# A change to a kernel

A Trainium2 kernel in raw Bass. Each change is traced through the code before it is run; then its result is given, and at the end why.

## The inputs

From the reference program:

~~~python
D_MODEL = 1024
BATCH = 1
SEQ = 512
DEPTH = 1
CHUNK = 64
HEAD_DIM = 64
ROPE_THETA = 10000.0
EPS = 1e-6
MAX_POS_OFFSET = 4096
SWA_Q_HEADS = 8
SWA_KV_HEADS = 2
SWA_WINDOW = 128
SWA_WINDOW_CHUNKS = SWA_WINDOW // CHUNK
SWA_Q_W = SWA_Q_HEADS * HEAD_DIM
SWA_KV_W = SWA_KV_HEADS * HEAD_DIM
SB_HEADS = 8
SB_W = SB_HEADS * HEAD_DIM
SB_QBLOCK = 128
IN_SPLITS = (SWA_Q_W, SWA_KV_W, SWA_KV_W, SB_W, SB_W, SB_W, D_MODEL, D_MODEL)
IN_W = sum(IN_SPLITS)
PEER_HEADS = 8
PEER_NKEYS = 128
PEER_EXPERTS = PEER_NKEYS * PEER_NKEYS
PEER_TOPK = 16
PEER_DKEY = 256
PEER_HALF = PEER_DKEY // 2
PEER_TOKEN_BLOCK = 128
N_MOD = 6
kernel_name = 'hybrid_swa_stickbreak_peer_block'
_drawn_inputs = setup_inputs
def setup_inputs(seed: int = 0) -> dict:
    key = jax.random.key(seed)
    ks = jax.random.split(key, 18)
    f32 = jnp.float32
    D = D_MODEL
    x = jax.random.normal(ks[0], (BATCH, SEQ, D), f32)
    c = jax.random.normal(ks[1], (BATCH, D), f32)
    offs = jax.random.randint(ks[2], (BATCH, 1), 0, MAX_POS_OFFSET, dtype=jnp.int32)
    positions = offs + jnp.arange(SEQ, dtype=jnp.int32)[None, :]
    norm1_g = 1.0 + 0.02 * jax.random.normal(ks[3], (DEPTH, D), f32)
    norm2_g = 1.0 + 0.02 * jax.random.normal(ks[4], (DEPTH, D), f32)
    final_g = 1.0 + 0.02 * jax.random.normal(ks[5], (D,), f32)
    w_ada = jax.random.normal(ks[6], (DEPTH, D, N_MOD * D), f32) * D ** -0.5
    b_ada = 0.02 * jax.random.normal(ks[7], (DEPTH, N_MOD * D), f32)
    w_in = jax.random.normal(ks[8], (DEPTH, D, IN_W), f32) * D ** -0.5
    sinks = 0.5 * jax.random.normal(ks[9], (DEPTH, SWA_Q_HEADS), f32)
    w_up_swa = jax.random.normal(ks[10], (DEPTH, SWA_Q_W, D), f32) * SWA_Q_W ** -0.5
    w_up_sb = jax.random.normal(ks[11], (DEPTH, SB_W, D), f32) * SB_W ** -0.5
    w_out = jax.random.normal(ks[12], (DEPTH, D, D), f32) * D ** -0.5
    w_query = jax.random.normal(ks[13], (DEPTH, D, PEER_HEADS * PEER_DKEY), f32) * D ** -0.5
    sub_keys = jax.random.normal(ks[14], (DEPTH, PEER_HEADS, 2, PEER_NKEYS, PEER_HALF), f32) * PEER_HALF ** -0.5
    expert_u = jax.random.normal(ks[15], (DEPTH, PEER_EXPERTS, D), f32) * D ** -0.5
    expert_v = 0.5 * jax.random.normal(ks[16], (DEPTH, PEER_EXPERTS, D), f32)
    return {'x': x, 'c': c, 'positions': positions, 'norm1_g': norm1_g, 'norm2_g': norm2_g,
            'final_g': final_g, 'w_ada': w_ada, 'b_ada': b_ada, 'w_in': w_in, 'sinks': sinks,
            'w_up_swa': w_up_swa, 'w_up_sb': w_up_sb, 'w_out': w_out, 'w_query': w_query,
            'sub_keys': sub_keys, 'expert_u': expert_u, 'expert_v': expert_v}
def setup_inputs(seed=0):
    import zlib
    import numpy as np
    out = dict(_drawn_inputs(seed))
    spreads = {}
    factors = {'norm1_g': 3.198, 'final_g': 2.694, 'sinks': 64.0, 'norm2_g': 4.296}
    for name, (base, spread) in spreads.items():
        noise = np.random.default_rng([zlib.crc32(name.encode()), seed]).standard_normal(out[name].shape)
        drawn = base * np.exp(spread * noise) if base else spread * noise
        out[name] = __import__('jax').numpy.asarray(drawn.astype(out[name].dtype))
    for name, factor in factors.items():
        out[name] = (out[name] * factor).astype(out[name].dtype)
    return out
~~~

## The kernel

This version passes the check below. Parts that the changes do not touch are left out, as marked.

~~~python
from contextlib import ExitStack
import numpy as np
import concourse.bass as bass
from concourse import mybir
P = 128
T = 512
D = 1024
TT = T // P
DC = D // P
NMOD = 6
HD = 64
PAIRS = 4
HEADS = 8
TOPK = 16
NK = 128
RING = 4
EARLY = 12
WITH_G = T // 8
ADA = (5, 5, 1, 1)
FREE = 1
EPS = 1e-6
BIG = -1e30
LOWEST = -3.0e38
MAGIC = 12582912.0
TWO_PI = 2 * np.pi
C1 = 6.28125
C2 = float(np.float32(1935.0 * 2.0 ** -20))
C3 = float(TWO_PI - C1 - C2)
ALU = mybir.AluOpType
ACT = mybir.ActivationFunctionType
F32 = mybir.dt.float32
F32R = mybir.dt.float32r
U32 = mybir.dt.uint32
I32 = mybir.dt.int32
AX = mybir.AxisListType
(K_ID, K_ONE, K_NTRI, K_NONE, K_SBM, K_CAUS, K_ROT, K_IOTA, K_NEVER, K_SWA, K_INV, K_END) = (
    0, 128, 256, 384, 512, 640, 768, 896, 1024, 1152, 1408, 1409)
S_C, S_G1, S_G2, S_GF, S_B, S_SINK, S_END = 0, 8, 16, 24, 32, 80, 88
class Steps:
    def __init__(self, engine, sem):
        self.engine, self.sem, self.n, self.at = engine, sem, 0, 0
    def __call__(self, instruction, apart=False):
        instruction.then_inc(self.sem, 1)
        self.n += 1
        if apart:
            self.wait_apart(self.sem, self.at + self.n)
        else:
            self.engine.wait_ge(self.sem, self.at + self.n)
    def wait_apart(self, sem, value):
        self.engine.wait_ge(sem, value)
        self.engine.memset(self.pad, 0.0)
    def enter(self, i, per_turn):
        self.before, self.per = self.n, per_turn
        self.at, self.n = i * per_turn + self.before, 0
    def leave(self, turns):
        assert self.n == self.per, (self.n, self.per)
        self.at, self.n = 0, self.before + turns * self.per
def row(a, i):
    return a[bass.ds(i, 1), :, :].rearrange("a p n -> p (a n)")
def build(nc, xT, small, consts, pos, w_ada, w_kava, w_pair, w_gate, w_up, w_out, w_qry, skT, euT, ev, outT):
    with ExitStack() as ctx:
        def sb(name, shape, dt=F32):
            return ctx.enter_context(nc.sbuf_tensor(name, shape, dt))
        def sem(name):
            return ctx.enter_context(nc.semaphore(name))
        ps = [ctx.enter_context(nc.psum_tensor(f"bank{n}", [P, 512], F32)) for n in range(8)]
        gelu_dram = nc.dram_tensor("gelu_scratch", (NK, P, T), F32, kind="Internal").ap()
        gates_dram = nc.dram_tensor("gates_scratch", (NK, P, T), F32, kind="Internal").ap()
        cst = sb("cst", [P, K_END])
        sml = sb("sml", [P, S_END])
        x = sb("x", [P, DC, T])
        h = sb("h", [P, DC, T])
        mod = sb("mod", [P, NMOD * DC])
        mul1 = sb("mul1", [P, DC])
        mul2 = sb("mul2", [P, DC])
        cact = sb("cact", [P, DC])
        var = sb("var", [P, T])
        rstd = sb("rstd", [P, T])
        pad = sb("pad", [P, 1])
        ident = cst[:, K_ID:K_ID + P]
        ones = cst[:, K_ONE:K_ONE + P]
        def part(m, k=None):
            return mod[:, m * DC:(m + 1) * DC] if k is None else mod[:, m * DC + k:m * DC + k + 1]
        ARENA = 164 * 256
        arena_at = -(-nc.sbuf_base // 64) * 64
        arena = nc.alloc_sbuf_tensor_at("arena", [P, ARENA], F32, offset=arena_at)
        top = [0]
        def carve(*shape, split=None):
            n = int(np.prod(shape))
            if split:
# ... lines 91 to 100 left out
        ring = carve(4, 4096)
# ... lines 102 to 104 left out
        cosT = carve(T)
        sinT = carve(T)
# ... lines 107 to 125 left out
        ident_r = carve(P, split="ident_r")
        window_r = carve(256, split="window_r")
        never_r = carve(P, split="never_r")
        after_r = carve(P, split="after_r")
# ... lines 130 to 139 left out
        squares2 = yB[:, 2:4, :]
# ... lines 141 to 179 left out
        ar = carve(2, 2, T, split="a_split")
        assert top[0] <= top_k_at
        squares3 = wgt
        smalls_in, x_in, kava_in, pair_in, sk_in = map(sem, ("smalls_in", "x_in", "kava_in", "pair_in", "sk_in"))
        ring_in = [sem(f"ring_in{s}") for s in range(4)]
        ring_free = [sem(f"ring_free{s}") for s in range(4)]
        ada_ready, ada_summed = sem("ada_ready"), sem("ada_summed")
        hi_ready, h_split, u_hi, u_split, v_hi, v_split, a_split = map(sem, (
            "hi_ready", "h_split", "u_hi", "u_split", "v_hi", "v_split", "a_split"))
        cact_ready, mod_ready = sem("cact_ready"), sem("mod_ready")
        sq_ready, sq_summed, var_ready, root_ready, norm_part, h_ready = map(sem, (
            "sq_ready", "sq_summed", "var_ready", "root_ready", "norm_part", "h_ready"))
        dve_steps, act_steps = sem("dve_steps"), sem("act_steps")
        angle_ready, trig_ready = sem("angle_ready"), sem("trig_ready")
        proj_done, q_raw_ready, rot_done, rope_ready, evac_done = map(sem, (
            "proj_done", "q_raw_ready", "rot_done", "rope_ready", "evac_done"))
        va_done, va_ready = sem("va_done"), sem("va_ready")
        masks_ready, early_in, early_ready = sem("masks_ready"), sem("early_in"), sem("early_ready")
# ... lines 198 to 202 left out
        out_done, x_ready = sem("out_done"), sem("x_ready")
# ... lines 204 to 219 left out
        last_turn = (NK - EARLY) // RING - 1
        y_ready, y_out = sem("y_ready"), sem("y_out")
        def start(engine, *sems):
            for s in sems:
                engine.sem_inc(s, FREE)
# ... lines 225 to 274 left out
            def load_v(r, first):
                for e in range(RING):
                    n = r * RING + e
                    if not first:
                        sp.wait_ge(v_split, r * RING + (e + 1 - RING))
                    sp.dma_start(vt[:, e, :], row(ev, n)).then_inc(v_in[e], 16)
                    if not first:
                        sp.wait_ge(w_ready, r * RING + (e + 1 - RING))
                    sp.dma_start(gt[:, e, :], row(gates_dram, n)).then_inc(g_in[e], 16)
                    if first:
                        sp.wait_ge(e_out[e % 2], 16 * EARLY // 2 + FREE)
                    sp.dma_start(gl[:, e, :], row(gelu_dram, n)).then_inc(g_in[e], 16)
# ... lines 287 to 297 left out
        def _(pool):
            start(pool, *stage_free)
            pool.wait_ge(va_done, 1)
            with pool.Fori(0, PAIRS) as i:
                pool.wait_ge(proj_done, i * 4 + 1)
                pool.dma_start(pairw.rearrange("p k n -> p (k n)"), row(w_pair, i)).then_inc(pair_in, 16)
            with pool.Fori(0, T // 128) as q:
                for c in range(2):
                    for b in range(2):
                        pool.wait_ge(staged[b], q * 16 + (8 * c + 8) + FREE)
                    for i0 in range(0, NK, NK // 2):
                        pool.dma_start(gates_dram[i0:i0 + NK // 2, :, bass.ds(q * 128 + c * 64, 64)].rearrange("i j t -> j i t"),
                                       stages[c][:, i0:i0 + NK // 2, :]).then_inc(g_out[c], 16)
                    pool.wait_ge(g_out[c], q * 32 + 32)
                    pool.sem_inc(stage_free[c], 1)
        @block.tensor
        def _(pe):
            start(pe, gate_done, *hot_done, qry_done, score_done, s_done, v_done)
            def rms_sum(first, squares):
                for k in range(DC):
                    pe.wait_ge(sq_ready, first + k + 1)
                    pe.matmul(ps[7][:], ones, squares[:, k % 2, :], start=(k == 0), stop=(k == DC - 1)).then_inc(sq_summed, 1)
            def ada_sum(n, b, bank, col):
                pe.wait_ge(ada_ready, n + 1)
                for m in range(4):
                    last = pe.matmul(bank[:, bass.ds(col + m, 1)], adap[:, b, m * P:(m + 1) * P], ones[:, 0:1], start=True, stop=True)
                last.then_inc(ada_summed, 1)
            rms_sum(0, spl)
            for n in range(4):
                ada_sum(n, n % 2, ps[6], n * 4)
            pe.wait_ge(h_ready, DC)
            pe.wait_ge(kava_in, 16)
            for k in range(DC):
                last = pe.matmul(ps[0][:], kavaw[:, k, 0:P], h[:, k, :], start=(k == 0), stop=(k == DC - 1))
            last.then_inc(proj_done, 1)
            for t in range(TT):
                for k in range(DC):
# ... lines 335 to 337 left out
            pe.wait_ge(q_raw_ready, 1)
            pe.matmul(ps[4][:], cst[:, K_ROT:K_ROT + P], qraw, start=True, stop=True).then_inc(rot_done, 1)
            pe.wait_ge(va_ready, 1)
            pe.wait_ge(rope_ready, 1)
            pe.wait_ge(masks_ready, 1)
            with pe.Fori(0, PAIRS) as i:
                pe.wait_ge(pair_in, i * 16 + 16)
# ... lines 345 to 351 left out
                for t in range(TT):
                    for k in range(DC):
                        last = pe.matmul(ps[3][:, t * P:(t + 1) * P], h[:, k, t * P:(t + 1) * P], pairw[:, k, 3 * P:4 * P],
                                         start=(k == 0), stop=(k == DC - 1))
                last.then_inc(proj_done, 1)
                for a in range(2):
                    ada_sum(i * 2 + (4 + a), a, ps[7], i * 8 + 4 * a)
                pe.wait_ge(q_raw_ready, i + 2)
                pe.wait_ge(at_ready, i * 8 + FREE)
                pe.matmul(ps[4][:], cst[:, K_ROT:K_ROT + P], qraw, start=True, stop=True).then_inc(rot_done, 1)
                pe.wait_ge(evac_done, i * 3 + 3)
                pe.wait_ge(rope_ready, i + 2)
                for a in range(2):
# ... lines 365 to 438 left out
            for m in range(DC):
                if m % 4 == 0:
                    pe.wait_ge(ring_in[m // 4], 16 * ADA[m // 4] + 48 + 16)
                if m >= 2:
                    pe.wait_ge(x_ready, m - 1)
                w = ring[:, m // 4, (m % 4) * 1024:(m % 4 + 1) * 1024].rearrange("p (k n) -> p k n", k=DC)
                for k in range(DC):
                    last = pe.matmul(ps[m % 2][:], w[:, k, :], merged[:, k, :], start=(k == 0), stop=(k == DC - 1))
                last.then_inc(out_done, 1)
            rms_sum(DC, squares2)
            pe.wait_ge(h_ready, 2 * DC)
            pe.wait_ge(sk_in, 16)
            with pe.Fori(0, HEADS // 2) as r:
                for s in range(2):
                    pe.wait_ge(ring_in[2 + s], r * 16 + (16 * ADA[2 + s] + 48 + 16))
                    pe.wait_ge(qry_ready, r * 4 + s * 2 + FREE)
                    w = ring[:, 2 + s, 0:2048].rearrange("p (k n) -> p k n", k=DC)
# ... lines 456 to 465 left out
                        last.then_inc(score_done, 1)
                    pe.wait_ge(e_in[s], r * 16 + 16)
                    pe.wait_ge(gelu_ready, r * 2 + FREE)
                    for k in range(DC):
                        last = pe.matmul(ps[4 + s][:], ute[:, s, k * P:(k + 1) * P], h[:, k, :], start=(k == 0), stop=(k == DC - 1))
                    last.then_inc(s_done, 1)
            for n in range(HEADS, EARLY):
                pe.wait_ge(e_in[n % 2], n // 2 * 16 + 16)
                pe.wait_ge(gelu_ready, min(n - 1, HEADS) + FREE)
                for k in range(DC):
                    last = pe.matmul(ps[4 + n % 4][:], ute[:, n % 2, k * P:(k + 1) * P], h[:, k, :], start=(k == 0), stop=(k == DC - 1))
                last.then_inc(s_done, 1)
            pe.wait_ge(slots_ready, 3 * HEADS)
            pe.wait_ge(score_ready, 2 * HEADS + FREE)
            for f in range(3):
                for t in range(TT):
                    last = pe.transpose(ps[f][:, t * P:(t + 1) * P], slots[:, f, t, :], ident)
                last.then_inc(slotsT_done, 1)
            pe.wait_ge(slotsT_ready, 3)
            PASSES = ((0, 0), (1, 0), (0, 1))
            def scores(r, e):
                pe.wait_ge(u_split, r * RING + (e + 1))
                pe.wait_ge(gelu_ready, r * RING + (EARLY + e - 1) + FREE)
                for k in range(DC):
                    for q, (wp, xp) in enumerate(PASSES):
                        last = pe.matmul(ps[e % 2][:], us[:, e % 2, wp, k * P:(k + 1) * P], hs[:, xp, k, :],
                                         start=(k == 0 and q == 0), stop=(k == DC - 1 and q == 2))
                last.then_inc(s_done, 1)
# ... lines 494 to 503 left out
            with pe.Fori(WITH_G // RING, (NK - EARLY) // RING) as r:
                for e in range(RING):
                    scores(r, e)
            def values(r, e, first=False):
                pe.wait_ge(v_split, r * RING + (e + 1))
                pe.wait_ge(a_split, r * RING + (e + 1))
                for k in range(DC):
                    for q, (wp, xp) in enumerate(PASSES):
                        last = pe.matmul(ps[k][:], vs[:, e % 2, wp, k * P:(k + 1) * P], ar[:, e % 2, xp, :],
                                         start=(first and q == 0), stop=True, skip_group_check=True)
                last.then_inc(v_done, 1)
# ... lines 515 to 521 left out
        @block.scalar
        def _(sa):
            start(sa, at_ready, qry_ready, score_ready, gelu_ready, *staged, *e_out, *gelu_out)
            act_ = nc.scalar.activation
            def squares(first, dst):
                for k in range(DC):
                    if k >= 2:
                        sa.wait_ge(sq_summed, first + k - 1)
                    act_(dst[:, k % 2, :], x[:, k, :], ACT.Square).then_inc(sq_ready, 1)
            def root(n):
                sa.wait_ge(var_ready, n)
                act_(rstd[:], var[:], ACT.Sqrt).then_inc(root_ready, 1)
            def modulate(n, mul, shift):
                for k in range(DC):
                    sa.wait_ge(norm_part, n * DC + k + 1)
                    act_(h[:, k, :], h[:, k, :], ACT.Identity, scale=mul[:, k:k + 1], bias=part(shift, k)).then_inc(h_ready, 1)
            sa.wait_ge(smalls_in, 48)
            act_(cact[:], sml[:, S_C:S_C + DC], ACT.Silu).then_inc(cact_ready, 1)
            sa.wait_ge(angle_ready, 2)
            act_(sinT, sinT, ACT.Sin).then_inc(trig_ready, 1)
            act_(cosT, cosT, ACT.Sin).then_inc(trig_ready, 1)
            sa.wait_ge(x_in, 16)
            squares(0, spl)
            root(1)
            sa.wait_ge(mod_ready, 1)
            modulate(0, mul1, 0)
            sa.wait_ge(proj_done, 1)
            act_(qraw, ps[0][:], ACT.Copy).then_inc(q_raw_ready, 1)
            sa.wait_ge(va_done, 1)
            act_(vA.rearrange("p a b -> p (a b)"), ps[1][:], ACT.Copy).then_inc(va_ready, 1)
            sa.wait_ge(rope_ready, 1)
            with sa.Fori(0, PAIRS) as i:
                sa.wait_ge(proj_done, i * 4 + 2)
                act_(qraw, ps[0][:], ACT.Copy, scale=HD ** -0.5).then_inc(q_raw_ready, 1)
                for c, dst in ((1, qB), (2, kB), (3, vB.rearrange("p a b -> p (a b)"))):
                    sa.wait_ge(proj_done, i * 4 + (2 + c))
                    act_(dst, ps[c][:], ACT.Copy, scale=HD ** -0.5 if c == 1 else 1.0).then_inc(evac_done, 1)
                for a in range(2):
                    for b in range(4):
                        sa.wait_ge(sb_scored, i * 8 + (a * 4 + b + 1))
                        act_(spl[:, b, b * P:T], ps[4 + b][:, b * P:T], ACT.Abs).then_inc(abs_ready, 1)
                    for b in range(4):
                        sa.wait_ge(abs_ready, i * 8 + (a * 4 + b + 1))
                        act_(spl[:, b, b * P:T], spl[:, b, b * P:T], ACT.Exp, scale=-1.0).then_inc(act_steps, 1)
                    sa.wait_ge(max_ready, i * 2 + (a + 1))
                    for t in range(TT):
                        act_(prob[:, t, :], ps[t // 2][:, (t % 2) * 256:(t % 2) * 256 + 256], ACT.Exp,
                             bias=mx[:, 4 + t:5 + t], accum_out=sk4[:, t:t + 1]).then_inc(swa_exp, 1)
                    act_(sk4[:, 4:8], mx[:, 4:8], ACT.Exp, bias=sml[:, bass.ds(i * 2 + (S_SINK + a), 1)]).then_inc(swa_exp, 1)
                    for b in range(4):
                        sa.wait_ge(act_steps, i * 8 + (a * 4 + b + 1))
                        act_(spl[:, b, b * P:T], spl[:, b, b * P:T], ACT.Ln, bias=1.0).then_inc(log_ready, 1)
                    sa.wait_ge(probT_done, i * 2 + (a + 1))
                    for c in range(2):
                        last = act_(probT[:, 2 * c:2 * c + 2, :].rearrange("p a b -> p (a b)"), ps[1 + 2 * c][:], ACT.Copy)
                    last.then_inc(probT_ready, 1)
                    for b in range(4):
                        sa.wait_ge(sb_summed, i * 8 + (a * 4 + b + 1))
                        act_(atB[:, b, b * P:T], ps[4 + b][:, b * P:T], ACT.Exp).then_inc(at_ready, 1)
            for m in range(DC):
                if m >= 2:
                    sa.wait_ge(merged_ready, m - 1 + FREE)
                for c, dst in enumerate((siga, sigb)):
                    if m < 4:
                        sa.wait_ge(early_ready, 2 * m + c + 1 + FREE)
                        gate = early_gates[:, 2 * m + c, :]
                    else:
                        sa.wait_ge(gate_done, 2 * m + c + 1 + FREE)
                        gate = ps[4 * (m % 2) + c][:]
                    act_(dst[:, m % 2, :], gate, ACT.Sigmoid).then_inc(sig_ready, 1)
            sa.wait_ge(x_ready, DC)
            squares(DC, squares2)
            root(2)
            sa.wait_ge(mod_ready, 2)
            modulate(1, mul2, 3)
            for k in range(DC):
                sa.wait_ge(h_ready, DC + k + 1)
                act_(hs[:, 0, k, :], h[:, k, :], ACT.Copy).then_inc(hi_ready, 1)
            with sa.Fori(0, HEADS // 2) as r:
                for s in range(2):
                    sa.wait_ge(score_done, r * 4 + 2 * s + FREE)
                    for c in range(2):
                        sa.wait_ge(qry_done, r * 4 + (2 * s + c + 1) + FREE)
                        act_(qv[:, c, :], ps[c][:], ACT.Copy).then_inc(qry_ready, 1)
                    sa.wait_ge(score_used, r * 2 + s + FREE)
                    for c in range(2):
                        sa.wait_ge(score_done, r * 4 + (2 * s + c + 1) + FREE)
                        act_(sc[:, c, :, :].rearrange("p a b -> p (a b)"), ps[2 + c][:], ACT.Copy).then_inc(score_ready, 1)
                    sa.wait_ge(s_done, r * 2 + (s + 1) + FREE)
                    sa.wait_ge(e_out[s], r * 16 + FREE)
                    act_(gele[:, s, :], ps[4 + s][:], ACT.Gelu).then_inc(gelu_ready, 1)
                    sa.wait_ge(gelu_ready, r * 2 + (s + 1) + FREE)
                    sa.dma_start(row(gelu_dram, r * 2 + s), gele[:, s, :]).then_inc(e_out[s], 16)
                    sa.wait_ge(best_ready, r * 2 + (s + 1))
                    act_(bv.rearrange("p a b -> p (a b)"), bv.rearrange("p a b -> p (a b)"), ACT.Exp).then_inc(best_exp, 1)
            for n in range(HEADS, EARLY):
                sa.wait_ge(s_done, n + 1 + FREE)
                sa.wait_ge(e_out[n % 2], n // 2 * 16 + FREE)
                act_(gele[:, n % 2, :], ps[4 + n % 4][:], ACT.Gelu).then_inc(gelu_ready, 1)
                sa.wait_ge(gelu_ready, n + 1 + FREE)
                sa.dma_start(gelu_dram[n], gele[:, n % 2, :]).then_inc(e_out[n % 2], 16)
            for f in range(3):
                sa.wait_ge(slotsT_done, f + 1)
                act_(slotsT[:, f, :], ps[f][:], ACT.Copy).then_inc(slotsT_ready, 1)
            def u_high(r, e):
                sa.wait_ge(u_in[e], r * 16 + 16)
                act_(us[:, e % 2, 0, :], ut[:, e, :], ACT.Copy).then_inc(u_hi, 1)
            def gelus(r, e, ahead=True):
                sa.wait_ge(s_done, r * RING + (EARLY + e + 1) + FREE)
                sa.wait_ge(gelu_out[e], r * 16 + FREE)
                act_(gel[:, e, :], ps[e % 2][:], ACT.Gelu).then_inc(gelu_ready, 1)
                if ahead:
                    u_high(r + (e + 2) // RING, (e + 2) % RING)
                sa.wait_ge(gelu_ready, r * RING + (EARLY + e + 1) + FREE)
                sa.dma_start(row(gelu_dram, r * RING + (EARLY + e)), gel[:, e, :]).then_inc(gelu_out[e], 16)
            for c in range(2):
                sa.wait_ge(e_out[c], 16 * EARLY // 2 + FREE)
            u_high(0, 0)
            u_high(0, 1)
            with sa.Fori(0, T // 128) as q:
                for c in range(2):
                    sa.wait_ge(stage_free[c], q + FREE)
                    with sa.Fori(0, 2) as r:
                        for e in range(RING):
                            gelus(q * 4 + r + 2 * c, e)
                            for b in range(2):
                                sa.wait_ge(hot_done[b], q * 16 + r * 4 + (8 * c + e + 1) + FREE)
                                act_(stages[c][:, :, bass.ds(r * 32 + (e * 8 + b * 4), 4)],
                                     ps[2 + b][:].rearrange("p (t i) -> p i t", t=4), ACT.Copy).then_inc(staged[b], 1)
            with sa.Fori(WITH_G // RING, last_turn) as r:
                for e in range(RING):
                    gelus(r, e)
            for e in range(RING):
                gelus(last_turn, e, ahead=(e < 2))
            def v_high(r, e):
                sa.wait_ge(v_in[e], r * 16 + 16)
                if not isinstance(r, int) or e >= 2:
                    sa.wait_ge(v_done, r * RING + (e - 1) + FREE)
                act_(vs[:, e % 2, 0, :], vt[:, e, :], ACT.Copy).then_inc(v_hi, 1)
            for e in range(RING):
                v_high(0, e)
            with sa.Fori(1, NK // RING) as r:
                for e in range(RING):
                    v_high(r, e)
            sa.wait_ge(x_ready, 2 * DC)
            squares(2 * DC, squares3)
            root(3)
        @block.vector
        def _(ve):
            start(ve, early_ready, *ring_free, oa_out, ob_out, merged_ready, score_used)
            nv = nc.vector
            step = Steps(ve, dve_steps)
            step.pad = pad[:]
            def inv_rms(n):
                ve.wait_ge(sq_summed, n * DC)
                nv.tensor_scalar(var[:], ps[7][:], 1.0 / D, EPS, ALU.mult, ALU.add).then_inc(var_ready, 1)
                ve.wait_ge(root_ready, n)
                step(nv.reciprocal(rstd[:], rstd[:]))
            def ada_product(n, slot, b, loads):
                ve.wait_ge(ring_in[slot], loads * 16)
                if not isinstance(n, int) or n >= 2:
                    ve.wait_ge(ada_summed, n - 1)
                w = ring[:, slot, :].rearrange("p (k n) -> p k n", k=DC)
                step(nv.tensor_scalar(adap[:, b, :], w[:, 0, :], cact[:, 0:1], None, ALU.mult))
                for k in range(1, DC):
                    ins = nv.scalar_tensor_tensor(adap[:, b, :], w[:, k, :], cact[:, k:k + 1], adap[:, b, :], ALU.mult, ALU.add)
                    if k < DC - 1:
                        step(ins)
                ins.then_inc(ada_ready, 1)
                ve.wait_ge(ada_ready, n + 1)
                ve.sem_inc(ring_free[slot], 1)
            ve.wait_ge(smalls_in, 48)
            step(nv.tensor_copy(turn, ang.bitcast(I32)))
            step(nv.tensor_scalar(ang, turn, cst[:, K_INV:K_INV + 1], None, ALU.mult))
            for dst, quarter in ((sinT, 0.0), (cosT, 0.25)):
                step(nv.tensor_scalar(turn, ang, 1 / TWO_PI, quarter, ALU.mult, ALU.add))
                step(nv.tensor_scalar(turn, turn, MAGIC, None, ALU.add))
                step(nv.tensor_scalar(turn, turn, -MAGIC, None, ALU.add))
                step(nv.scalar_tensor_tensor(dst, turn, -C1, ang, ALU.mult, ALU.add))
                step(nv.scalar_tensor_tensor(dst, turn, -C2, dst, ALU.mult, ALU.add))
                step(nv.scalar_tensor_tensor(dst, turn, -C3, dst, ALU.mult, ALU.add))
                step(nv.tensor_scalar(dst, dst, quarter * TWO_PI, None, ALU.add))
                nv.tensor_scalar(dst, dst, -3.1415925, 3.1415925, ALU.max, ALU.min).then_inc(angle_ready, 1)
            ve.wait_ge(cact_ready, 1)
            for n in range(2):
                ada_product(n, n, n % 2, 1)
            inv_rms(1)
            for k in range(DC):
                ve.wait_ge(x_in, 16)
                nv.tensor_tensor(h[:, k, :], x[:, k, :], rstd[:], ALU.mult).then_inc(norm_part, 1)
            for n in range(2, 4):
                ada_product(n, n, n % 2, 1)
            for dst, col in ((ident_r, K_ID), (window_r, K_SWA), (never_r, K_NEVER), (after_r, K_SBM)):
                ins = nv.tensor_copy(dst, cst[:, col:col + dst.shape[-1]])
            ins.then_inc(masks_ready, 1)
            ve.wait_ge(ada_summed, 4)
            step(nv.tensor_tensor(mod[:, 0:16], ps[6][:, 0:16], sml[:, S_B:S_B + 16], ALU.add))
            nv.scalar_tensor_tensor(mul1[:], part(1), 1.0, sml[:, S_G1:S_G1 + DC], ALU.add, ALU.mult).then_inc(mod_ready, 1)
            def rope(n, dst):
                ve.wait_ge(q_raw_ready, n)
                step(nv.tensor_tensor(dst, qraw, cosT, ALU.mult))
                ve.wait_ge(rot_done, n)
                step(nv.tensor_tensor(ang, ps[4][:], sinT, ALU.mult))
                nv.tensor_tensor(dst, dst, ang, ALU.add).then_inc(rope_ready, 1)
            ve.wait_ge(trig_ready, 2)
            rope(1, kR)
            with ve.Fori(0, PAIRS) as i:
                step.enter(i, 24)
                for a in range(2):
                    ada_product(i * 2 + (4 + a), a, a, i + 2)
                rope(i + 2, qR)
                for a in range(2):
                    lo, hi = a * HD, (a + 1) * HD
                    ve.wait_ge(swa_scored, i * 2 + (a + 1))
                    for c in range(2):
                        ins = nv.tensor_reduce(mx[:, 2 * c:2 * c + 2], ps[c][:].rearrange("p (a b) -> p a b", a=2), AX.X, ALU.max)
                    step(ins)
                    nv.tensor_scalar(mx[:, 4:8], mx[:, 0:4], sml[:, bass.ds(i * 2 + (S_SINK + a), 1)], -1.0,
                                     ALU.max, ALU.mult).then_inc(max_ready, 1)
                    ve.wait_ge(swa_exp, i * 10 + (a * 5 + 5))
                    step(nv.tensor_tensor(sk4[:, 8:12], sk4[:, 0:4], sk4[:, 4:8], ALU.add))
                    step(nv.reciprocal(sk4[:, 12:16], sk4[:, 8:12]))
                    for t in range(TT):
                        ins = nv.tensor_scalar(prob[:, t, :], prob[:, t, :], sk4[:, 12 + t:13 + t], None, ALU.mult)
                    ins.then_inc(prob_ready, 1)
                    for b in range(4):
                        ve.wait_ge(log_ready, i * 8 + (a * 4 + b + 1))
# ... lines 749 to 751 left out
                    for b in range(4):
                        nv.tensor_tensor(spl[:, b, b * P:(b + 1) * P], spl[:, b, b * P:(b + 1) * P], cst[:, K_CAUS:K_CAUS + P],
                                         ALU.mult).then_inc(sp_ready, 1)
                    ve.wait_ge(gate_done, i * 2 + (a + 1) + FREE)
                    nv.tensor_copy(early_gates[:, bass.ds(i * 2 + a, 1), :].rearrange("p a n -> p (a n)"), ps[2][:]).then_inc(early_ready, 1)
                    ve.wait_ge(oa_done, i * 2 + (a + 1))
                    nv.tensor_copy(yA[lo:hi, bass.ds(i, 1), :].rearrange("p a n -> p (a n)"), ps[0][lo:hi, :]).then_inc(oa_out, 1)
                    ve.wait_ge(ob_done, i * 2 + (a + 1))
                    nv.tensor_copy(yB[lo:hi, bass.ds(i, 1), :].rearrange("p a n -> p (a n)"), ps[1][lo:hi, :]).then_inc(ob_out, 1)
                step.leave(PAIRS)
            ve.wait_ge(ada_summed, 12)
            step(nv.tensor_tensor(mod[:, 16:48], ps[7][:, 0:32], sml[:, S_B + 16:S_B + 48], ALU.add))
            nv.scalar_tensor_tensor(mul2[:], part(4), 1.0, sml[:, S_G2:S_G2 + DC], ALU.add, ALU.mult).then_inc(mod_ready, 1)
            for m in range(DC):
                b = m % 2
                ve.wait_ge(sig_ready, 2 * m + 2)
                ve.wait_ge(up_done, m + 1)
                nv.tensor_tensor(ma[:, b, :], siga[:, b, :], ps[4 * b + 2][:], ALU.mult)
                step(nv.tensor_tensor(mb[:, b, :], sigb[:, b, :], ps[4 * b + 3][:], ALU.mult))
                nv.tensor_tensor(merged[:, m, :], ma[:, b, :], mb[:, b, :], ALU.add).then_inc(merged_ready, 1)
            for m in range(DC):
                ve.wait_ge(out_done, m + 1)
                nv.scalar_tensor_tensor(x[:, m, :], ps[m % 2][:], part(2, m), x[:, m, :], ALU.mult, ALU.add).then_inc(x_ready, 1)
            inv_rms(2)
            for k in range(DC):
                nv.tensor_tensor(h[:, k, :], x[:, k, :], rstd[:], ALU.mult).then_inc(norm_part, 1)
            for k in range(DC):
                ve.wait_ge(hi_ready, k + 1)
# ... lines 780 to 839 left out
            def u_low(r, e):
                ve.wait_ge(u_hi, r * RING + (e + 1))
                nv.tensor_tensor(us[:, e % 2, 1, :], ut[:, e, :], us[:, e % 2, 0, :].bitcast(F32), ALU.subtract).then_inc(u_split, 1)
# ... lines 843 to 849 left out
                            def col(f):
                                return slotsT[:, f, bass.ds(r * 32 + (e * 8 + b * 4 + q), 1)]
# ... lines 852 to 860 left out
            def weigh(r, e):
                b = e % 2
                ve.wait_ge(g_in[e], r * 32 + 32)
                nv.tensor_tensor(wgt[:, b, :], gl[:, e, :], gt[:, e, :], ALU.mult).then_inc(w_ready, 1)
                ve.wait_ge(v_hi, r * RING + (e + 1))
                nv.tensor_tensor(vs[:, b, 1, :], vt[:, e, :], vs[:, b, 0, :].bitcast(F32), ALU.subtract).then_inc(v_split, 1)
                ve.wait_ge(w_ready, r * RING + (e + 1))
                nv.tensor_copy(ar[:, b, 0, :], wgt[:, b, :]).then_inc(a_hi, 1)
                ve.wait_ge(a_hi, r * RING + (e + 1))
                nv.tensor_tensor(ar[:, b, 1, :], wgt[:, b, :], ar[:, b, 0, :].bitcast(F32), ALU.subtract).then_inc(a_split, 1)
# ... lines 871 to 882 left out
def constants():
# ... lines 884 to 897 left out
    k[:, K_IOTA:K_IOTA + P] = f
    q, c = np.arange(P)[:, None] // HD, np.arange(2 * P)[None, :] // HD - 2
    ok = (c == q) | (c == q - 1)
    k[:, K_SWA:K_SWA + 256] = np.where(ok, 0.0, BIG)
    k[:, K_NEVER:K_NEVER + P] = BIG
    k[:, K_INV] = np.float32(10000.0) ** (-(np.arange(P) % half).astype(np.float32) / np.float32(half))
    return k
def kernel(x, c, positions, norm1_g, norm2_g, final_g, w_ada, b_ada, w_in, sinks,
           w_up_swa, w_up_sb, w_out, w_query, sub_keys, expert_u, expert_v):
    import concourse.bacc as bacc
    from concourse.bass_utils import run_bass_kernel_spmd
    def columns(v):
        return np.asarray(v).reshape(-1, P).T
    def tiles(w):
        w = np.asarray(w)
        return w.reshape(w.shape[0] // P, P, w.shape[1]).transpose(1, 0, 2)
    order = np.array([h * HD + d for i in range(PAIRS) for h in (i, i + PAIRS) for d in range(HD)])
    pair_sinks = np.asarray(sinks)[0][[h for i in range(PAIRS) for h in (i, i + PAIRS)]]
    small = np.concatenate([columns(c[0]), columns(norm1_g[0]), columns(norm2_g[0]), columns(final_g),
                            columns(b_ada[0]), np.repeat(pair_sinks[None], P, 0)], 1)
    wi = np.asarray(w_in)[0]
    qa, kv, qb, kb, vb, g = (wi[:, 0:512][:, order], wi[:, 512:768], wi[:, 768:1280], wi[:, 1280:1792],
                             wi[:, 1792:2304], wi[:, 2304:])
    pair = np.stack([tiles(np.concatenate([w[:, i * P:(i + 1) * P] for w in (qa, qb, kb, vb)], 1)).reshape(P, -1)
                     for i in range(PAIRS)])
    gate = np.stack([tiles(np.concatenate([g[:, m * P:(m + 1) * P], g[:, D + m * P:D + (m + 1) * P]], 1)).reshape(P, -1)
                     for m in range(DC)])
    ups = np.concatenate([np.asarray(w_up_swa)[0][order], np.asarray(w_up_sb)[0]], 0)
    up = np.stack([tiles(ups[:, m * P:(m + 1) * P]).reshape(P, -1) for m in range(DC)])
    wo = np.asarray(w_out)[0]
    out = np.stack([tiles(wo[:, m * P:(m + 1) * P]).reshape(P, -1) for m in range(DC)])
    wq = np.asarray(w_query)[0]
    qry = np.stack([tiles(wq[:, m * 256:(m + 1) * 256]).reshape(P, -1) for m in range(HEADS)])
    wa = np.asarray(w_ada)[0]
    ada = np.stack([tiles(wa[:, m * 512:(m + 1) * 512]).reshape(P, -1) for m in range(12)])
    skT = np.asarray(sub_keys)[0].reshape(2 * HEADS, NK, P).transpose(2, 0, 1)
    eu = np.asarray(expert_u)[0].reshape(NK, P, DC, P).transpose(0, 3, 2, 1).reshape(NK, P, DC * P)
    arrays = {
        "xT": tiles(np.asarray(x)[0].T), "small": small, "consts": constants(), "pos": np.asarray(positions),
        "w_ada": ada, "w_kava": tiles(kv), "w_pair": pair, "w_gate": gate, "w_up": up, "w_out": out, "w_qry": qry,
        "skT": skT, "euT": eu, "ev": np.asarray(expert_v)[0].reshape(NK, P, D),
    }
    nc = bacc.Bacc("TRN2", target_bir_lowering=False, num_devices=1)
    arrays = {k: np.ascontiguousarray(a) for k, a in arrays.items()}
    args = [nc.dram_tensor(k, a.shape, mybir.dt.from_np(a.dtype), kind="ExternalInput").ap() for k, a in arrays.items()]
    args.append(nc.dram_tensor("outT", (P, DC, T), F32, kind="ExternalOutput").ap())
    build(nc, *args)
    got = run_bass_kernel_spmd(nc, [arrays], core_ids=[0]).results[0]["outT"]
    return np.ascontiguousarray(got.transpose(2, 1, 0)).reshape(1, T, D)
~~~

## The check

Each version is built for the chip and then run in the instruction-level simulator with its race detector on. The run must end, and the outputs must be finite and agree with the reference within bounds. A version can fail by a data race, a semaphore race, a deadlock, NaN or inf, wrong values, a read of memory that it has not written, or a refusal by the build. The simulator fills memory that was never written with NaN and refuses most reads of bytes that still belong to an earlier tile.

## Change 1, to the kernel above

~~~diff
--- before.py
+++ after.py
@@ -33,8 +33,8 @@
 U32 = mybir.dt.uint32
 I32 = mybir.dt.int32
 AX = mybir.AxisListType
-(K_ID, K_ONE, K_NTRI, K_NONE, K_SBM, K_CAUS, K_ROT, K_IOTA, K_NEVER, K_SWA, K_INV, K_END) = (
-    0, 128, 256, 384, 512, 640, 768, 896, 1024, 1152, 1408, 1409)
+(K_ID, K_ONE, K_NTRI, K_NONE, K_SBM, K_CAUS, K_ROT, K_IOTA, K_NEVER, K_SWA, K_INV, K_EPS, K_END) = (
+    0, 128, 256, 384, 512, 640, 768, 896, 1024, 1152, 1408, 1409, 1410)
 S_C, S_G1, S_G2, S_GF, S_B, S_SINK, S_END = 0, 8, 16, 24, 32, 80, 88
 class Steps:
     def __init__(self, engine, sem):
@@ -74,7 +74,6 @@
         mul1 = sb("mul1", [P, DC])
         mul2 = sb("mul2", [P, DC])
         cact = sb("cact", [P, DC])
-        var = sb("var", [P, T])
         rstd = sb("rstd", [P, T])
         pad = sb("pad", [P, 1])
         ident = cst[:, K_ID:K_ID + P]
@@ -183,12 +182,12 @@
         smalls_in, x_in, kava_in, pair_in, sk_in = map(sem, ("smalls_in", "x_in", "kava_in", "pair_in", "sk_in"))
         ring_in = [sem(f"ring_in{s}") for s in range(4)]
         ring_free = [sem(f"ring_free{s}") for s in range(4)]
-        ada_ready, ada_summed = sem("ada_ready"), sem("ada_summed")
+        ada_ready, ada_summed, ada_direct = sem("ada_ready"), sem("ada_summed"), sem("ada_direct")
         hi_ready, h_split, u_hi, u_split, v_hi, v_split, a_split = map(sem, (
             "hi_ready", "h_split", "u_hi", "u_split", "v_hi", "v_split", "a_split"))
         cact_ready, mod_ready = sem("cact_ready"), sem("mod_ready")
-        sq_ready, sq_summed, var_ready, root_ready, norm_part, h_ready = map(sem, (
-            "sq_ready", "sq_summed", "var_ready", "root_ready", "norm_part", "h_ready"))
+        sq_ready, sq_summed, root_ready, norm_part, h_ready = map(sem, (
+            "sq_ready", "sq_summed", "root_ready", "norm_part", "h_ready"))
         dve_steps, act_steps = sem("dve_steps"), sem("act_steps")
         angle_ready, trig_ready = sem("angle_ready"), sem("trig_ready")
         proj_done, q_raw_ready, rot_done, rope_ready, evac_done = map(sem, (
@@ -313,8 +312,8 @@
         @block.tensor
         def _(pe):
             start(pe, gate_done, *hot_done, qry_done, score_done, s_done, v_done)
-            def rms_sum(first, squares):
-                for k in range(DC):
+            def rms_sum(first, squares, chunks=range(DC)):
+                for k in chunks:
                     pe.wait_ge(sq_ready, first + k + 1)
                     pe.matmul(ps[7][:], ones, squares[:, k % 2, :], start=(k == 0), stop=(k == DC - 1)).then_inc(sq_summed, 1)
             def ada_sum(n, b, bank, col):
@@ -323,8 +322,16 @@
                     last = pe.matmul(bank[:, bass.ds(col + m, 1)], adap[:, b, m * P:(m + 1) * P], ones[:, 0:1], start=True, stop=True)
                 last.then_inc(ada_summed, 1)
             rms_sum(0, spl)
-            for n in range(4):
+            for n in range(2):
                 ada_sum(n, n % 2, ps[6], n * 4)
+            pe.wait_ge(cact_ready, 1)
+            pe.wait_ge(ring_in[3], 16)
+            for m in range(4):
+                for k in range(DC):
+                    last = pe.matmul(ps[6][:, 12 + m:13 + m], ring[:, 3, k * 512 + m * P:k * 512 + (m + 1) * P], cact[:, k:k + 1],
+                                     start=(k == 0), stop=(k == DC - 1))
+            last.then_inc(ada_direct, 1)
+            ada_sum(2, 0, ps[6], 8)
             pe.wait_ge(h_ready, DC)
             pe.wait_ge(kava_in, 16)
             for k in range(DC):
@@ -355,7 +362,7 @@
                                          start=(k == 0), stop=(k == DC - 1))
                 last.then_inc(proj_done, 1)
                 for a in range(2):
-                    ada_sum(i * 2 + (4 + a), a, ps[7], i * 8 + 4 * a)
+                    ada_sum(i * 2 + (3 + a), 1 - a, ps[7], i * 8 + 4 * a)
                 pe.wait_ge(q_raw_ready, i + 2)
                 pe.wait_ge(at_ready, i * 8 + FREE)
                 pe.matmul(ps[4][:], cst[:, K_ROT:K_ROT + P], qraw, start=True, stop=True).then_inc(rot_done, 1)
@@ -445,7 +452,9 @@
                 for k in range(DC):
                     last = pe.matmul(ps[m % 2][:], w[:, k, :], merged[:, k, :], start=(k == 0), stop=(k == DC - 1))
                 last.then_inc(out_done, 1)
-            rms_sum(DC, squares2)
+                if m:
+                    rms_sum(DC, squares2, [m - 1])
+            rms_sum(DC, squares2, [DC - 1])
             pe.wait_ge(h_ready, 2 * DC)
             pe.wait_ge(sk_in, 16)
             with pe.Fori(0, HEADS // 2) as r:
@@ -469,18 +478,21 @@
                     for k in range(DC):
                         last = pe.matmul(ps[4 + s][:], ute[:, s, k * P:(k + 1) * P], h[:, k, :], start=(k == 0), stop=(k == DC - 1))
                     last.then_inc(s_done, 1)
-            for n in range(HEADS, EARLY):
+            def early_scores(n):
                 pe.wait_ge(e_in[n % 2], n // 2 * 16 + 16)
                 pe.wait_ge(gelu_ready, min(n - 1, HEADS) + FREE)
                 for k in range(DC):
                     last = pe.matmul(ps[4 + n % 4][:], ute[:, n % 2, k * P:(k + 1) * P], h[:, k, :], start=(k == 0), stop=(k == DC - 1))
                 last.then_inc(s_done, 1)
+            for n in range(HEADS, EARLY - 1):
+                early_scores(n)
             pe.wait_ge(slots_ready, 3 * HEADS)
             pe.wait_ge(score_ready, 2 * HEADS + FREE)
             for f in range(3):
                 for t in range(TT):
                     last = pe.transpose(ps[f][:, t * P:(t + 1) * P], slots[:, f, t, :], ident)
                 last.then_inc(slotsT_done, 1)
+            early_scores(EARLY - 1)
             pe.wait_ge(slotsT_ready, 3)
             PASSES = ((0, 0), (1, 0), (0, 1))
             def scores(r, e):
@@ -525,26 +537,28 @@
             act_ = nc.scalar.activation
             def squares(first, dst):
                 for k in range(DC):
+                    if first:
+                        sa.wait_ge(x_ready, first - DC + k + 1)
                     if k >= 2:
                         sa.wait_ge(sq_summed, first + k - 1)
                     act_(dst[:, k % 2, :], x[:, k, :], ACT.Square).then_inc(sq_ready, 1)
             def root(n):
-                sa.wait_ge(var_ready, n)
-                act_(rstd[:], var[:], ACT.Sqrt).then_inc(root_ready, 1)
+                sa.wait_ge(sq_summed, n * DC)
+                act_(rstd[:], ps[7][:], ACT.Sqrt, scale=1.0 / D, bias=cst[:, K_EPS:K_EPS + 1]).then_inc(root_ready, 1)
             def modulate(n, mul, shift):
                 for k in range(DC):
                     sa.wait_ge(norm_part, n * DC + k + 1)
                     act_(h[:, k, :], h[:, k, :], ACT.Identity, scale=mul[:, k:k + 1], bias=part(shift, k)).then_inc(h_ready, 1)
             sa.wait_ge(smalls_in, 48)
             act_(cact[:], sml[:, S_C:S_C + DC], ACT.Silu).then_inc(cact_ready, 1)
-            sa.wait_ge(angle_ready, 2)
-            act_(sinT, sinT, ACT.Sin).then_inc(trig_ready, 1)
-            act_(cosT, cosT, ACT.Sin).then_inc(trig_ready, 1)
             sa.wait_ge(x_in, 16)
             squares(0, spl)
             root(1)
             sa.wait_ge(mod_ready, 1)
             modulate(0, mul1, 0)
+            sa.wait_ge(angle_ready, 2)
+            act_(sinT, sinT, ACT.Sin).then_inc(trig_ready, 1)
+            act_(cosT, cosT, ACT.Sin).then_inc(trig_ready, 1)
             sa.wait_ge(proj_done, 1)
             act_(qraw, ps[0][:], ACT.Copy).then_inc(q_raw_ready, 1)
             sa.wait_ge(va_done, 1)
@@ -589,7 +603,6 @@
                         sa.wait_ge(gate_done, 2 * m + c + 1 + FREE)
                         gate = ps[4 * (m % 2) + c][:]
                     act_(dst[:, m % 2, :], gate, ACT.Sigmoid).then_inc(sig_ready, 1)
-            sa.wait_ge(x_ready, DC)
             squares(DC, squares2)
             root(2)
             sa.wait_ge(mod_ready, 2)
@@ -614,12 +627,14 @@
                     sa.dma_start(row(gelu_dram, r * 2 + s), gele[:, s, :]).then_inc(e_out[s], 16)
                     sa.wait_ge(best_ready, r * 2 + (s + 1))
                     act_(bv.rearrange("p a b -> p (a b)"), bv.rearrange("p a b -> p (a b)"), ACT.Exp).then_inc(best_exp, 1)
-            for n in range(HEADS, EARLY):
+            def early_gelu(n):
                 sa.wait_ge(s_done, n + 1 + FREE)
                 sa.wait_ge(e_out[n % 2], n // 2 * 16 + FREE)
                 act_(gele[:, n % 2, :], ps[4 + n % 4][:], ACT.Gelu).then_inc(gelu_ready, 1)
                 sa.wait_ge(gelu_ready, n + 1 + FREE)
                 sa.dma_start(gelu_dram[n], gele[:, n % 2, :]).then_inc(e_out[n % 2], 16)
+            for n in range(HEADS, EARLY - 1):
+                early_gelu(n)
             for f in range(3):
                 sa.wait_ge(slotsT_done, f + 1)
                 act_(slotsT[:, f, :], ps[f][:], ACT.Copy).then_inc(slotsT_ready, 1)
@@ -634,10 +649,11 @@
                     u_high(r + (e + 2) // RING, (e + 2) % RING)
                 sa.wait_ge(gelu_ready, r * RING + (EARLY + e + 1) + FREE)
                 sa.dma_start(row(gelu_dram, r * RING + (EARLY + e)), gel[:, e, :]).then_inc(gelu_out[e], 16)
+            u_high(0, 0)
+            u_high(0, 1)
+            early_gelu(EARLY - 1)
             for c in range(2):
                 sa.wait_ge(e_out[c], 16 * EARLY // 2 + FREE)
-            u_high(0, 0)
-            u_high(0, 1)
             with sa.Fori(0, T // 128) as q:
                 for c in range(2):
                     sa.wait_ge(stage_free[c], q + FREE)
@@ -651,19 +667,20 @@
             with sa.Fori(WITH_G // RING, last_turn) as r:
                 for e in range(RING):
                     gelus(r, e)
-            for e in range(RING):
-                gelus(last_turn, e, ahead=(e < 2))
             def v_high(r, e):
                 sa.wait_ge(v_in[e], r * 16 + 16)
                 if not isinstance(r, int) or e >= 2:
                     sa.wait_ge(v_done, r * RING + (e - 1) + FREE)
                 act_(vs[:, e % 2, 0, :], vt[:, e, :], ACT.Copy).then_inc(v_hi, 1)
             for e in range(RING):
+                gelus(last_turn, e, ahead=(e < 2))
+                if e < 2:
+                    v_high(0, e)
+            for e in range(2, RING):
                 v_high(0, e)
             with sa.Fori(1, NK // RING) as r:
                 for e in range(RING):
                     v_high(r, e)
-            sa.wait_ge(x_ready, 2 * DC)
             squares(2 * DC, squares3)
             root(3)
         @block.vector
@@ -673,8 +690,6 @@
             step = Steps(ve, dve_steps)
             step.pad = pad[:]
             def inv_rms(n):
-                ve.wait_ge(sq_summed, n * DC)
-                nv.tensor_scalar(var[:], ps[7][:], 1.0 / D, EPS, ALU.mult, ALU.add).then_inc(var_ready, 1)
                 ve.wait_ge(root_ready, n)
                 step(nv.reciprocal(rstd[:], rstd[:]))
             def ada_product(n, slot, b, loads):
@@ -691,6 +706,22 @@
                 ve.wait_ge(ada_ready, n + 1)
                 ve.sem_inc(ring_free[slot], 1)
             ve.wait_ge(smalls_in, 48)
+            ve.wait_ge(cact_ready, 1)
+            for n in range(2):
+                ada_product(n, n, n % 2, 1)
+            inv_rms(1)
+            for k in range(DC):
+                ve.wait_ge(x_in, 16)
+                nv.tensor_tensor(h[:, k, :], x[:, k, :], rstd[:], ALU.mult).then_inc(norm_part, 1)
+            ada_product(2, 2, 0, 1)
+            ve.wait_ge(ada_direct, 1)
+            ve.sem_inc(ring_free[3], 1)
+            for dst, col in ((ident_r, K_ID), (window_r, K_SWA), (never_r, K_NEVER), (after_r, K_SBM)):
+                ins = nv.tensor_copy(dst, cst[:, col:col + dst.shape[-1]])
+            ins.then_inc(masks_ready, 1)
+            ve.wait_ge(ada_summed, 3)
+            step(nv.tensor_tensor(mod[:, 0:16], ps[6][:, 0:16], sml[:, S_B:S_B + 16], ALU.add))
+            nv.scalar_tensor_tensor(mul1[:], part(1), 1.0, sml[:, S_G1:S_G1 + DC], ALU.add, ALU.mult).then_inc(mod_ready, 1)
             step(nv.tensor_copy(turn, ang.bitcast(I32)))
             step(nv.tensor_scalar(ang, turn, cst[:, K_INV:K_INV + 1], None, ALU.mult))
             for dst, quarter in ((sinT, 0.0), (cosT, 0.25)):
@@ -702,21 +733,6 @@
                 step(nv.scalar_tensor_tensor(dst, turn, -C3, dst, ALU.mult, ALU.add))
                 step(nv.tensor_scalar(dst, dst, quarter * TWO_PI, None, ALU.add))
                 nv.tensor_scalar(dst, dst, -3.1415925, 3.1415925, ALU.max, ALU.min).then_inc(angle_ready, 1)
-            ve.wait_ge(cact_ready, 1)
-            for n in range(2):
-                ada_product(n, n, n % 2, 1)
-            inv_rms(1)
-            for k in range(DC):
-                ve.wait_ge(x_in, 16)
-                nv.tensor_tensor(h[:, k, :], x[:, k, :], rstd[:], ALU.mult).then_inc(norm_part, 1)
-            for n in range(2, 4):
-                ada_product(n, n, n % 2, 1)
-            for dst, col in ((ident_r, K_ID), (window_r, K_SWA), (never_r, K_NEVER), (after_r, K_SBM)):
-                ins = nv.tensor_copy(dst, cst[:, col:col + dst.shape[-1]])
-            ins.then_inc(masks_ready, 1)
-            ve.wait_ge(ada_summed, 4)
-            step(nv.tensor_tensor(mod[:, 0:16], ps[6][:, 0:16], sml[:, S_B:S_B + 16], ALU.add))
-            nv.scalar_tensor_tensor(mul1[:], part(1), 1.0, sml[:, S_G1:S_G1 + DC], ALU.add, ALU.mult).then_inc(mod_ready, 1)
             def rope(n, dst):
                 ve.wait_ge(q_raw_ready, n)
                 step(nv.tensor_tensor(dst, qraw, cosT, ALU.mult))
@@ -728,7 +744,7 @@
             with ve.Fori(0, PAIRS) as i:
                 step.enter(i, 24)
                 for a in range(2):
-                    ada_product(i * 2 + (4 + a), a, a, i + 2)
+                    ada_product(i * 2 + (3 + a), a, 1 - a, i + 2)
                 rope(i + 2, qR)
                 for a in range(2):
                     lo, hi = a * HD, (a + 1) * HD
@@ -759,7 +775,7 @@
                     ve.wait_ge(ob_done, i * 2 + (a + 1))
                     nv.tensor_copy(yB[lo:hi, bass.ds(i, 1), :].rearrange("p a n -> p (a n)"), ps[1][lo:hi, :]).then_inc(ob_out, 1)
                 step.leave(PAIRS)
-            ve.wait_ge(ada_summed, 12)
+            ve.wait_ge(ada_summed, 11)
             step(nv.tensor_tensor(mod[:, 16:48], ps[7][:, 0:32], sml[:, S_B + 16:S_B + 48], ALU.add))
             nv.scalar_tensor_tensor(mul2[:], part(4), 1.0, sml[:, S_G2:S_G2 + DC], ALU.add, ALU.mult).then_inc(mod_ready, 1)
             for m in range(DC):
@@ -901,6 +917,7 @@
     k[:, K_SWA:K_SWA + 256] = np.where(ok, 0.0, BIG)
     k[:, K_NEVER:K_NEVER + P] = BIG
     k[:, K_INV] = np.float32(10000.0) ** (-(np.arange(P) % half).astype(np.float32) / np.float32(half))
+    k[:, K_EPS] = EPS
     return k
 def kernel(x, c, positions, norm1_g, norm2_g, final_g, w_ada, b_ada, w_in, sinks,
            w_up_swa, w_up_sb, w_out, w_query, sub_keys, expert_u, expert_v):
~~~

### Trace

1. The hunks, in order.
- Constants: `K_EPS` = 1409, `K_END` = 1410. `cst` grows by one column and `var` is dropped.
- Semaphores: `ada_direct` added, `var_ready` removed.
- PE: `rms_sum` takes `chunks`. Block 3 of ada goes straight from `ring[:, 3]` and `cact` into `ps[6]` columns 12 to 15. `ada_sum` in the pair loop runs n = 3..10.
- PE, out projection: `rms_sum` is interleaved with it, on `ps[7]` and `squares2`.
- PE: `early_scores(11)` moves behind the transposes.
- ACT: `squares` waits on `x_ready` per chunk. `root` reads `ps[7]` itself. Sin moves after `modulate`. The two block waits on `x_ready` go. `u_high(0, 0)`, `u_high(0, 1)`, `early_gelu(11)` and `v_high(0, 0..1)` move.
- DVE: `inv_rms` loses the sum wait and the `var` write. The trig block moves after `mod_ready`. ada indices and counts change to 3, 3 + a and 11.
- `constants`: the new column is filled with EPS.

2. `root`: `act_(rstd[:], ps[7][:], ACT.Sqrt, scale=1.0 / D, bias=cst[:, K_EPS:K_EPS + 1])`. Does each operand exist and is each legal? The Trainium skill (ScalarE page) gives func(scale * in + bias) with a per-partition pointer bias, and ACT may read PSUM. Column 1409 is set by `k[:, K_EPS] = EPS`. ACT has passed `smalls_in` 48, the same gate under which DVE reads `cst` column 1408. The array size inside `constants` is left out. PE completion is covered by `sq_summed, n * DC`, and `root_ready` orders the DVE reciprocal, so the removed `var_ready` pair is replaced.

3. Direct ada. `ring_in[3]` ≥ 16 is the first load, the one that `ada_product(3, 3, 1, 1)` used. `cact_ready` 1 covers `cact`. For m = 0..3, eight matmuls accumulate into column 12 + m, each group closed before the next starts. A start clears the written-bits of the bank but keeps the data (PSUM page), so earlier columns survive. The later `ada_sum(2, 0, ps[6], 8)` writes columns 8 to 11. DVE reads `ps[6][:, 0:16]` after `ada_direct` 1 and `ada_summed` 3. `ring_free[3]` is still raised once, after the PE has read the slot. All sixteen columns are written and ordered.

4. Shifted ada counts. DVE makes n = 0, 1, 2, then i = 0 gives n = 3 (slot 0, b = 1) and n = 4 (slot 1, b = 0); i = 3 gives 9 and 10. Each waits `ada_summed, n - 1`: n = 3 needs 2, so the b = 1 read of n = 1 is over. PE uses `1 - a` and waits `ada_ready, n + 1`. Total 11, matching `ada_summed, 11`. Slots 0 and 1 take loads 2 to 5 as `ADA` says. Steps per turn: 14 from the two products as before, so 24 stays.

5. Start-up order. Can ACT and DVE block each other? ACT needs `x_in`, squares and `sq_summed` 8, then `root`. DVE needs `cact_ready`, then `root_ready` 1. PE runs `rms_sum` first, then `ada_sum` 0 and 1. `modulate` needs `mod_ready`, which DVE reaches without `angle_ready`. The trig steps follow on DVE, Sin follows on ACT, and `rope(1, kR)` waits `trig_ready` 2. No cycle. Where `turn` and `ang` lie is left out.

6. Interleaved second norm. PE at m = 1 issues out chunk 1, then waits `sq_ready` 9. That needs ACT square 0, which needs `x_ready` 1, which needs `out_done` 1, already issued. At m = 7 PE waits `sq_ready` 15 for chunk 6, which needs `x_ready` 7 and `out_done` 7. ACT at k = 2 waits `sq_summed` 9, raised after chunk 0. Who last used `ps[7]`? The merge of m = 7 read `ps[4 * 1 + 3]` under `step` on DVE, before any `x_ready`. Closed. `squares2` lies in `yB`, whose up matmuls were done by `up_done` 8, before the first `x_ready`.

7. Third norm: the same `squares` with first = 16. Before, ACT waited `sa.wait_ge(x_ready, 2 * DC)` ahead of all eight squares. Now k = 0 waits `x_ready, first - DC + k + 1` = 9, one residual update. What does bank 7 hold then? `values` ends with `ps[k][:]` for k = 0..7, so all eight banks carry expert sums, and bank 7 is the sum for chunk 7. DVE drains them while raising `x_ready` from 8 to 16. `rms_sum` always targets `ps[7][:]`; at k = 0 it waits only `sq_ready, first + 1` = 17 and has `start=(k == 0)`.

8. Timing of that place: at `x_ready` 9 ACT squares chunk 0 into `squares3`, `sq_ready` becomes 17, and PE may overwrite `ps[7]`. DVE still has to read `ps[7]` for chunk 7, which carries the sixteenth `x_ready`. Nothing printed orders PE's write after that read. Formerly the chain was DVE's eighth drain, `x_ready` 16, ACT square, `sq_ready` 17, PE. The deleted wait was its first link.

9. Could the drain order save it? Only if chunk 7 were drained first; but then `x_ready` 9 would not cover x chunk 0, which ACT squares at k = 0, and that access would be unordered. Either order leaves an unordered pair. The calls on PE (lines 515 to 521) and the DVE drain (within 871 to 882) are left out; a PE wait on `x_ready` 16 there would close it, and in the old code `sq_ready` alone sufficed. The collision rule of the PSUM page makes this worse: a TensorE write with a VectorE read on one bank is itself a hardware error.

10. Early experts. `early_scores(11)` writes `ps[7]`, last read by `root(2)` before `h_ready` 16. ACT drains `slotsT` without needing score 11, so the transposes cannot wait on it. `scores(0, 0)` needs `gelu_ready` 12, that is eleven gelus, and `slotsT_ready` 3 frees `ps[0]`. Counts close. `u_high` now precedes the `e_out` waits; whether `us` shares bytes with `gele` is in the left-out carve lines.

11. `v_high(0, 0)` now stands between the last turn's gelus 0 and 1. It waits `v_in[0]` ≥ 16. If SP loads `vt` only after all scores, ACT would hold back gelu 1, which `scores(last_turn, 3)` needs; SP's waits before `load_v` are left out, as is any sharing between `vs` and `us`. These stay open and carry little weight.

12. Weighing. The early ada, root, trig and second-norm changes hold. The firm finding is the third norm: with the block wait on `x_ready` 16 gone, PE's first sum into `ps[7]` is unordered with DVE's read of the expert sum in `ps[7]`. It also would spoil chunk 7, but the race detector meets the unordered pair first. A deadlock at `v_high` is only possible. The forecast is a data race on PSUM bank 7.

Verdict before the run: it fails with a data race (chance of passing: 13 in 100).

### Result

The version failed with a data race.

~~~text
PsumBankConflict: PSUM bank conflict (core 0): PE WRITE(bank7) and the earlier DVE READ(bank7) both use PSUM bank 7, partitions 0-31, and nothing orders them: the earlier instruction is DVE instruction #2703 and engine PE is only synchronized with DVE instructions through #2696.
Prior Instruction I-4208 : DVE TensorScalarPtr out=[dt.float32@x_set+3584:[[4096, 128], [1, 512]]] in=[dt.float32@bank7_set:[[512, 128], [1, 512]], dt.float32@mod_set+47:[[48, 128], [1, 1]], dt.float32@x_set+3584:[[4096, 128], [1, 512]]] op0=AluOpType.mult reverse0=False op1=AluOpType.add reverse1=False apply_transpose=False is_tensor_scalar_addr=False is_scalar_tensor_tensor=True is_tensor_tensor_scan=False negate_second_output=False  update:S[x_ready]++1
Current Instruction I-1817 :  PE Matmult wait:S[sq_ready]>=17 out=[dt.float32@bank7_set:[[512, 128], [1, 512]]] in=[dt.float32@arena_49_set+12288:[[41984, 128], [1, 512]], dt.float32@cst_set+128:[[1410, 128], [1, 128]]] start_tensor_calc=True stop_tensor_calc=False tile_size=(128, 128) tile_position=(0, 0)  update:S[sq_summed]++1
~~~

## Trying a fix

Steps 7 to 9 found it: PE's I-1817 passes `sq_ready` 17, ordering DVE only through #2696, while I-4208, #2703, still reads bank 7. PE must wait for `x_ready` 16 before its third sum; waiting in `rms_sum` keeps ACT's chunkwise waits. The second norm needs none.

~~~diff
--- before.py
+++ after.py
@@ -314,4 +314,6 @@
             start(pe, gate_done, *hot_done, qry_done, score_done, s_done, v_done)
             def rms_sum(first, squares, chunks=range(DC)):
+                if first == 2 * DC:
+                    pe.wait_ge(x_ready, first)
                 for k in chunks:
                     pe.wait_ge(sq_ready, first + k + 1)
~~~

PE now starts the third sum only after all sixteen `x_ready` increments, so the read of bank 7 for chunk 7 is ordered first. DVE's drains do not need the third squares, so ACT waiting at k = 2 closes no cycle. No count changes. The call that passes 2 * DC is likely in the left-out lines, and the tail after this sum has not yet run; both are small risks. Chance of passing: 94 in 100.

The patched version passed the check.

The pass confirms that waiting for `x_ready` 16 on PE cures the fault, and bears out the guess that the left-out call passes 2 * DC; the patched version was not run on a chip. "PE must wait" is too strong: a full wait on ACT ahead of `squares(2 * DC, squares3)` would also do. Given up is most overlap: squares from k = 2 on wait for `sq_summed` 17, so only two can precede the last drain.

## Why change 1 failed

The deciding rule is in the message, and the PSUM page of the Trainium skill agrees: a TensorE write and a VectorE read of one bank and quadrant must be ordered. Before the change, the full wait on ACT, followed by `sq_ready`, supplied that order. A chip could be harmed as well, by `PSUM_COLLISION` with wrong data, or by chunk 7's sum being overwritten before it is read (not run).

The trace in hindsight. Steps 7 and 8 decided it, and both hold: the wait for one chunk in place of eight, and the bank that chunk 7 still occupied. Step 9 noted that a PE wait on the left-out lines could close it; the message shows no such wait in effect, and the patch puts one into `rms_sum`. The doubts of steps 10 and 11, shared bytes under `u_high` and a block at `v_high`, rested on left-out lines. The patched version keeps both placements and passes, so neither fails this check.

To carry over. When a wait for all chunks becomes one wait per chunk, check what else the full wait protected, here the PSUM bank that the next stage's first matmul overwrites while the last chunk is still to be read from it.
